# A change to a kernel

A Trainium2 kernel in raw Bass. Each change is traced through the code before it is run; then its result is given, and at the end why.

## The inputs

From the reference program:

~~~python
D_MODEL = 2048
BATCH = 1
SEQ = 256
DEPTH = 2
CHUNK = 64
N_MIXERS = 2
N_RET_LAYERS = (DEPTH + 1) // 2
N_SSD_LAYERS = DEPTH // 2
RMS_EPS = 1e-6
RET_HEAD_DK = 256
RET_HEADS = D_MODEL // RET_HEAD_DK
RET_QK = RET_HEADS * RET_HEAD_DK
RET_HEAD_DV = 2 * RET_HEAD_DK
RET_V = RET_HEADS * RET_HEAD_DV
RET_IN = 2 * RET_QK + 2 * RET_V
ROPE_BASE = 10000.0
GN_EPS = 1e-5
SSD_EXPAND = 2
SSD_D_INNER = SSD_EXPAND * D_MODEL
SSD_HEADDIM = 64
SSD_HEADS = SSD_D_INNER // SSD_HEADDIM
SSD_GROUPS = 8
SSD_HEADS_PER_GROUP = SSD_HEADS // SSD_GROUPS
SSD_STATE = 128
SSD_CONV_W = 4
SSD_CONV_DIM = SSD_D_INNER + 2 * SSD_GROUPS * SSD_STATE
SSD_IN = SSD_D_INNER + SSD_CONV_DIM + SSD_HEADS
SSD_NORM_GROUPS = SSD_GROUPS
D_FF = 4 * D_MODEL
kernel_name = "hybrid_retention_ssd_sandwich_trunk"
_drawn_inputs = setup_inputs
def setup_inputs(seed: int = 0) -> dict:
    key = jax.random.key(seed)
    ks = jax.random.split(key, 20)
    f32 = jnp.float32
    def nrm(k, shape, scale):
        return jax.random.normal(k, shape, f32) * scale
    def gain(k, shape):
        return 1.0 + 0.05 * jax.random.normal(k, shape, f32)
    x = jax.random.normal(ks[0], (BATCH, SEQ, D_MODEL), f32)
    norm_mix_pre = gain(ks[1], (DEPTH, D_MODEL))
    norm_mix_post = gain(ks[2], (DEPTH, D_MODEL))
    norm_ffn_pre = gain(ks[3], (DEPTH, D_MODEL))
    norm_ffn_post = gain(ks[4], (DEPTH, D_MODEL))
    ret_w_in = nrm(ks[5], (N_RET_LAYERS, D_MODEL, RET_IN), D_MODEL ** -0.5)
    ret_gn_w = gain(ks[6], (N_RET_LAYERS, RET_V))
    ret_w_out = nrm(ks[7], (N_RET_LAYERS, RET_V, D_MODEL), RET_V ** -0.5)
    ssd_w_in = nrm(ks[8], (N_SSD_LAYERS, D_MODEL, SSD_IN), D_MODEL ** -0.5)
    ssd_conv_w = nrm(ks[9], (N_SSD_LAYERS, SSD_CONV_W, SSD_CONV_DIM), SSD_CONV_W ** -0.5)
    ssd_conv_b = nrm(ks[10], (N_SSD_LAYERS, SSD_CONV_DIM), 0.02)
    dt0 = jnp.exp(jax.random.uniform(ks[11], (N_SSD_LAYERS, SSD_HEADS), f32,
                                     math.log(1e-3), math.log(1e-1)))
    ssd_dt_bias = dt0 + jnp.log(-jnp.expm1(-dt0))
    ssd_a_log = jnp.log(jax.random.uniform(ks[12], (N_SSD_LAYERS, SSD_HEADS), f32, 1.0, 16.0))
    ssd_d = gain(ks[13], (N_SSD_LAYERS, SSD_HEADS))
    ssd_norm_w = gain(ks[14], (N_SSD_LAYERS, SSD_D_INNER))
    ssd_w_out = nrm(ks[15], (N_SSD_LAYERS, SSD_D_INNER, D_MODEL), SSD_D_INNER ** -0.5)
    mlp_w_up = nrm(ks[16], (DEPTH, D_MODEL, D_FF), D_MODEL ** -0.5)
    mlp_w_down = nrm(ks[17], (DEPTH, D_FF, D_MODEL), D_FF ** -0.5)
    return {"x": x,
            "norm_mix_pre": norm_mix_pre, "norm_mix_post": norm_mix_post,
            "norm_ffn_pre": norm_ffn_pre, "norm_ffn_post": norm_ffn_post,
            "ret_w_in": ret_w_in, "ret_gn_w": ret_gn_w, "ret_w_out": ret_w_out,
            "ssd_w_in": ssd_w_in, "ssd_conv_w": ssd_conv_w, "ssd_conv_b": ssd_conv_b,
            "ssd_dt_bias": ssd_dt_bias, "ssd_a_log": ssd_a_log, "ssd_d": ssd_d,
            "ssd_norm_w": ssd_norm_w, "ssd_w_out": ssd_w_out,
            "mlp_w_up": mlp_w_up, "mlp_w_down": mlp_w_down}
def setup_inputs(seed=0):
    import zlib
    import numpy as np
    out = dict(_drawn_inputs(seed))
    spreads = {}
    factors = {'ssd_conv_b': 4.194, 'ssd_d': 3.108}
    for name, (base, spread) in spreads.items():
        noise = np.random.default_rng([zlib.crc32(name.encode()), seed]).standard_normal(out[name].shape)
        drawn = base * np.exp(spread * noise) if base else spread * noise
        out[name] = __import__('jax').numpy.asarray(drawn.astype(out[name].dtype))
    for name, factor in factors.items():
        out[name] = (out[name] * factor).astype(out[name].dtype)
    return out
~~~

## The kernel

This version passes the check below. Parts that the changes do not touch are left out, as marked.

~~~python
from contextlib import ExitStack
import numpy as np
import concourse.bass as bass
from concourse import mybir
ALU = mybir.AluOpType
ACT = mybir.ActivationFunctionType
AX_X = mybir.AxisListType.X
F32 = mybir.dt.float32
F32R = mybir.dt.float32r
BF16 = mybir.dt.bfloat16
P = 128
SEQ = 256
T = SEQ // P
D = 2048
KT = D // P
NB = 512
# ... lines 17 to 21 left out
NBANK = 4
DECAY_CHUNK = 64
HEADS = 8
DK = 256
DV = 512
PAIRS = HEADS // 2
INNER = 4096
GROUPS = 8
SHEADS = 64
HPG = SHEADS // GROUPS
HD = 64
TAPS = 4
CONV_KT = 48
FF_GROUPS = 4
RMS_EPS = 1e-6
# ... lines 37 to 50 stand in the diff
        self.full = turns * NBANK + (static + 1)
        self.turn = turns + static // NBANK
        self.static, self.turns = static, turns
    def __add__(self, n):
# ... lines 55 to 60 stand in the diff
    def next(self):
        self.n += 1
        return self.base + self.n
    def loop(self, i, per):
        self.start, self.per = self.base + self.n, per
        self.base, self.n = i * per + self.start, 0
    def end(self, times):
        assert self.n == self.per, (self.n, self.per)
        self.base, self.n = self.start + times * self.per, 0
def hybrid_trunk(nc, x, norm_mix_pre, norm_mix_post, norm_ffn_pre, norm_ffn_post, ret_w_in, ret_gn_w,
                 ret_w_out, ssd_w_in, ssd_conv_w, ssd_conv_b, ssd_dt_bias, ssd_a_log, ssd_d, ssd_norm_w,
                 ssd_w_out, mlp_w_up, mlp_w_down, rot_cos, rot_sin, ret_decay, masks, out):
    with ExitStack() as ctx:
        def sb(name, shape, dt=F32):
            return ctx.enter_context(nc.sbuf_tensor(name, shape, dt))
        def sem(name):
            return ctx.enter_context(nc.semaphore(name))
# ... lines 78 to 85 left out
        cols = sb("cols", [P, NCOLS])
        mask = sb("mask", [P, 3, P])
        ident, upto, after = mask[:, 0, :], mask[:, 1, :], mask[:, 2, :]
# ... lines 89 to 91 left out
        rstd = sb("rstd", [P, 8, T])
# ... lines 93 to 125 left out
        rows = part(10752, 4, P)
        acc = part(0, T, D)
        mw = part(4096, T, D)
        zt = part(8192, 2, 2, NB)
        wpost = part(10240, D)
# ... lines 131 to 154 left out
        gemm = ctx.enter_context(nc.psum_tensor("gemm", [P, 2, T, NB], F32))
        banks = ctx.enter_context(nc.psum_tensor("banks", [P, NBANK, NB], F32))
        raw_full = [sem(f"raw_full{i}") for i in range(RAW)]
        hi_ready, lo_ready, chunk_done = sem("hi_ready"), sem("lo_ready"), sem("chunk_done")
        drained = [sem(f"drained{i}") for i in range(2)]
# ... lines 160 to 169 stand in the diff
        head_rstd_ready, y_scaled = sem("head_rstd_ready"), sem("y_scaled")
        rms_cols_ready, ht_lo_ready = sem("rms_cols_ready"), sem("ht_lo_ready")
        conv_done = sem("conv_done")
        squared, acc_zero, mw_ready = sem("squared"), sem("acc_zero"), sem("mw_ready")
        dtw_hi_ready, dtw_lo_ready = sem("dtw_hi_ready"), sem("dtw_lo_ready")
        dt_abs, dt_exp, a_exp, da_ready = sem("dt_abs"), sem("dt_exp"), sem("a_exp"), sem("da_ready")
        woff_ready, conv_silu, bcg_ready = sem("woff_ready"), sem("conv_silu"), sem("bcg_ready")
        da_masked, m_done, x_ready, gated = sem("da_masked"), sem("m_done"), sem("x_ready"), sem("gated")
# ... lines 178 to 189 stand in the diff
            def load_unit(u, w, kt0, col):
                for c in range(CH):
                    free = u * CH + (c - RAW + 1)
                    if not isinstance(free, int) or free > 0:
                        sp.wait_ge(lo_ready, free)
                    sp.dma_start(w_raw[:, c % RAW, :, :],
                                 w[:, bass.ds(kt0 + CK * c, CK), bass.ds(col, NB)]
                                 ).then_inc(raw_full[c % RAW], 16)
            def load_pair(p):
                u = p * 6 + U_RET
                load_unit(u, w_in_v, 0, p * 512)
                if not isinstance(p, int):
                    f = Fill(F_RET + 3, (p - 1) * 3)
                    sp.wait_ge(consumed[f.bank], f.turn + 1)
# ... lines 204 to 210 left out
            def load_out(u0, w):
                for b in range(4):
                    for half in range(2):
                        load_unit(u0 + 2 * b + half, w, KT * half, NB * b)
            def load_mlp(u0, layer):
                with sp.Fori(0, FF_GROUPS) as g:
                    for j in range(4):
# ... lines 218 to 223 stand in the diff
                             ).then_inc(x_full[i], 16)
            load_pair(0)
            with sp.Fori(1, PAIRS) as p:
# ... lines 227 to 229 left out
            for k, col in enumerate((8192, 8704, 9216, 9728)):
                load_unit(U_SSD + k, w_si_v, 0, col)
            with sp.Fori(1, GROUPS + 1) as g1:
                load_unit(g1 * 2 + (U_SSD + 2), w_si_v, 0, g1 * NB + (INNER - NB))
                load_unit(g1 * 2 + (U_SSD + 3), w_si_v, 0, g1 * NB + (-NB))
# ... lines 235 to 241 stand in the diff
        @block.tensor
        def _(pe):
            def chunk(u, c, hi, lo, kt0, par, start, stop):
# ... lines 245 to 269 left out
            def unit(u, par, turn, hi=ut_hi, lo=ut_lo, kt0=0, start=True, stop=True, turned=False, before={}, after_={}):
                if start and (not isinstance(turn, int) or turn > 0):
                    pe.wait_ge(drained[par], turn * 4)
# ... lines 273 to 283 left out
            def free(f):
                if not isinstance(f.turn, int) or f.turn > 0:
                    pe.wait_ge(consumed[f.bank], f.turn)
            def turn_to_channels(f, src):
                free(f)
                for kk in range(2):
                    for t in range(T):
                        at = SEQ * kk + P * t
                        tr = pe.transpose(banks[:, f.bank, at:at + P], src(t, kk), ident)
                tr.then_inc(bank_full, 1)
            def norm_fill(phase, j):
# ... lines 295 to 310 stand in the diff
            def rms_fill(f, n, src):
                pe.wait_ge(rms_cols_ready, n)
                free(f)
# ... lines 314 to 325 stand in the diff
                    g = f + (2 * hh + mt)
                    free(g)
                    w = SEQ - P * mt
                    for k in range(2):
                        s_ = pe.matmul(banks[:, g.bank, 0:w], kt_[:, hh, k, P * mt:P * (mt + 1)],
                                       qt[:, hh, k, P * mt:SEQ], start=(k == 0), stop=(k == 1))
                    s_.then_inc(bank_full, 1)
            def values(p, fs, f, hh):
                for mt in range(T):
                    g = fs + (2 * hh + mt)
                    pe.wait_ge(consumed[g.bank], g.turn + 1)
                pe.wait_ge(drained[hh], (p * 3 + (B_RET + 1)) * 4 + 4)
                for t in range(T):
# ... lines 339 to 344 left out
                    v_.then_inc(bank_full, 1)
# ... lines 346 to 352 left out
            def pair_rest(p):
# ... lines 354 to 357 left out
                                              5: [lambda: scores(p, pair_fill(p, 0), 1)]})
                unit(u + 4, 0, b + 2)
                unit(u + 5, 1, b + 2, after_={1: [lambda: values(p, pair_fill(p, 0), pair_fill(p, 4), 0)],
# ... lines 361 to 367 stand in the diff
                pair_rest(p)
            def yt_wait(f):
                return [lambda: pe.wait_ge(consumed[f.bank], f.turn + 1)]
            def out_projection(u0, b0, tail0, tail1, waits0, waits1):
# ... lines 372 to 410 left out
            def dt_back():
# ... lines 412 to 415 left out
                for t in range(T):
                    tr = pe.transpose(banks[:, f.bank, SHEADS * t:SHEADS * (t + 1)],
                                      dt_t[0:SHEADS, P * t:P * (t + 1)], ident[0:SHEADS, 0:SHEADS])
                tr.then_inc(bank_full, 1)
            def decay_sums():
# ... lines 421 to 432 left out
            def group_seg(g, f, i):
                pe.wait_ge(da_masked, g * 4 + (i + 1))
                free(f + i)
                pe.matmul(banks[:, (f + i).bank, :], after, mm[:, i, :], start=True, stop=True
                          ).then_inc(bank_full, 1)
            def back_fills(g, f):
                pe.wait_ge(conv_silu, g * 2 + 10)
                for t in range(T):
# ... lines 441 to 444 left out
                    b_.then_inc(bank_full, 1)
            def group_y(g, f):
                pe.wait_ge(x_ready, g * 5 + 3)
                pe.wait_ge(m_done, g * 4 + 4)
                for t in range(T):
# ... lines 450 to 454 left out
                    y_.then_inc(bank_full, 1)
                free(f + 2)
                pe.matmul(banks[:, (f + 2).bank, :], cb[:, 1, :], xoff, start=True, stop=True
                          ).then_inc(bank_full, 1)
            def group_out(g, f):
                pe.wait_ge(group_scaled, g * 2 + 2)
                for i in range(2):
# ... lines 462 to 468 stand in the diff
                4: [lambda: group_cb(0, Fill(F_G0)), lambda: group_seg(0, Fill(F_G0 + 1), 0)],
                5: [lambda: group_seg(0, Fill(F_G0 + 1), 1)],
                6: [lambda: group_seg(0, Fill(F_G0 + 1), 2)],
                7: [lambda: group_seg(0, Fill(F_G0 + 1), 3)]})
            unit(U_SSD + 5, 1, B_SSD + 2, after_={6: [lambda: back_fills(0, Fill(F_G0 + 5))]})
            with pe.Fori(1, GROUPS) as g:
                def gf(idx):
                    return Fill(F_G1 + idx, (g - 1) * 3)
                unit_t(g * 2 + (U_SSD + 4), 0, g + (B_SSD + 2), after_={
                    2: [lambda: group_y(g - 1, gf(0))],
                    4: [lambda: group_cb(g, gf(3)), lambda: group_seg(g, gf(4), 0)],
                    5: [lambda: group_seg(g, gf(4), 1)],
# ... lines 481 to 491 stand in the diff
        @block.scalar
        def _(act):
            def slot(u, c):
# ... lines 495 to 508 left out
            def block_done(u):
                act.wait_ge(chunk_done, u * CH + CH)
            def split_fill(f, dst, k, col, ready):
                act.wait_ge(bank_full, f.full)
                if col is None:
                    act.activation(dst[:, bass.ds(k, 2), :].rearrange("p a b -> p (a b)"), banks[:, f.bank, :], ACT.Copy
                                   ).then_inc(ready, 1)
# ... lines 516 to 519 left out
                s_.then_inc(ready, 1)
            def square(src, t, total, n):
                if not isinstance(n, int) or n >= T:
                    act.wait_ge(squares_done, n - (T - 1))
                act.activation(junk[:, t, :], src, ACT.Square, accum_out=total).then_inc(squares_done, 1)
            def norm_hi(phase, j):
                split_fill(Fill(F_PHASE[phase] + j), ut_hi, 2 * j, COL_PRE[phase] + 2 * j, ut_hi_ready)
            def squares(phase, b):
# ... lines 528 to 534 stand in the diff
            def root(k):
                act.wait_ge(var_ready, k + 1)
                act.activation(std[:, k, :], var[:, k, :], ACT.Sqrt).then_inc(std_ready, 1)
# ... lines 538 to 565 stand in the diff
                act.dma_start(dst, src.to_broadcast([P, SHEADS])
                              ).then_inc(ssdc_full, 16)
            def load_wpost(src, f_or_u):
                act.wait_ge(chunk_done, f_or_u * CH)
# ... lines 570 to 576 stand in the diff
                block_done(u)
                act.wait_ge(rstd_ready, k + 1)
                for t in range(T):
                    act.activation(dst[:, t, :], gemm[:, par, t, :], func, scale=rstd[:, k, t:t + 1]
                                   ).then_inc(drained[par], 2)
# ... lines 582 to 607 left out
            def out_projection(u0, k, post, tail0, tail1):
                for b in range(4):
                    at = dict(tail0) if b == 0 else {0: [lambda b=b: square_block(u0 + 2 * b - 1, (b - 1) % 2, k, b - 1)]}
                    unit(u0 + 2 * b, at)
                    at = dict(tail1) if b == 0 else {}
# ... lines 613 to 617 left out
            def mlp(phase, u0, post):
                def hidden(g, j):
                    block_done(g * 8 + (u0 + j))
                    for i in range(2):
                        act.activation(zt[:, j % 2, i, :], gemm[:, j % 2, i, :], ACT.Relu).then_inc(drained[j % 2], 2)
# ... lines 623 to 627 left out
                def rest(g, last):
                    u = g * 8 + u0
                    for j in range(1, 5):
                        unit(u + j, {0: [lambda j=j: hidden(g, j - 1)], 2: [lambda j=j: hidden_hi(g, j - 1)]})
# ... lines 632 to 639 stand in the diff
                b_last = b0 + 4 * (FF_GROUPS - 1) + 2
                first_unit(phase, u0)
                with act.Fori(0, FF_GROUPS - 1) as g:
                    rest(g, False)
                    unit(g * 8 + (u0 + 8))
# ... lines 645 to 657 left out
            def exp_a():
                act.wait_ge(ssdc_full, 48)
                act.activation(a_bc, a_bc, ACT.Exp).then_inc(a_exp, 1)
            def exp_edges():
                f = Fill(F_DECAY)
                act.wait_ge(bank_full, f.full)
# ... lines 664 to 680 left out
            def group_root(g):
                act.wait_ge(group_var_ready, g + 1)
                act.activation(group_std[:, :], group_var[:, :], ACT.Sqrt).then_inc(group_std_ready, 1)
            def group_hi(g, f):
                for i in range(2):
                    split_fill(f + i, yt_hi, g * 4 + 2 * i, g * 4 + (COL_SN + 2 * i), yt_hi_ready)
# ... lines 687 to 705 left out
            def x_silu(g):
                return {3 + 2 * i: [lambda i=i: conv_out(g * 2 + 8, i, conv[:, 2 * i:2 * i + 2, :])] for i in range(2)}
            unit(U_SSD + 5, merged({0: [lambda: exp_seg(Fill(F_G0 + 1), 3)]}, x_silu(0)))
            with act.Fori(1, GROUPS) as g:
                def gf(idx):
                    return Fill(F_G1 + idx, (g - 1) * 3)
                u = g * 2 + (U_SSD + 4)
                unit(u, {0: [lambda: evacuate_block(u - 1, 1, sz, ACT.Silu, 4)],
                         5: [lambda: exp_seg(gf(4), 0)], 6: [lambda: exp_seg(gf(4), 1)],
# ... lines 715 to 725 stand in the diff
        def _(dve):
            steps = Steps()
            def slot(u, c):
# ... lines 729 to 739 left out
            def block_done(u):
                dve.wait_ge(chunk_done, u * CH + CH)
            def split_fill(f, hi, lo, k, col, ready, n):
                dve.wait_ge(ready, n)
                if col is None:
                    dve.tensor_tensor(lo[:, k:k + 2, :].rearrange("p a b -> p (a b)"), banks[:, f.bank, :],
                                      hi[:, k:k + 2, :].rearrange("p a b -> p (a b)").bitcast(F32),
                                      ALU.subtract).then_inc(consumed[f.bank], 1)
# ... lines 748 to 753 left out
                s_.then_inc(consumed[f.bank], 1)
            def norm_lo(phase, j):
                split_fill(Fill(F_PHASE[phase] + j), ut_hi, ut_lo, 2 * j, COL_PRE[phase] + 2 * j,
                           ut_hi_ready, 8 * phase + j + 1)
            def mean_square(k):
                n = steps.next()
                dve.tensor_reduce(var[:, k, :], ssq[:, k, :, :], AX_X, ALU.add).then_inc(dve_step, 1)
                dve.wait_ge(dve_step, n)
                dve.tensor_scalar(var[:, k, :], var[:, k, :], 1.0 / D, RMS_EPS, ALU.mult, ALU.add
                                  ).then_inc(var_ready, 1)
            def inverse(k):
                dve.wait_ge(std_ready, k + 1)
                dve.reciprocal(rstd[:, k, :], std[:, k, :]).then_inc(rstd_ready, 1)
            def pre_norm(phase):
                dve.wait_ge(squares_done, squares_before(2 * phase) + 8)
                mean_square(2 * phase)
                inverse(2 * phase)
                if phase % 2 == 1:
                    dve.wait_ge(rstd_ready, 2 * phase + 1)
                    n = steps.next()
# ... lines 774 to 809 stand in the diff
                dve.wait_ge(rstd_ready, k + 1)
                dve.tensor_copy(dst, rstd[:, k, :].unsqueeze(2).to_broadcast([P, T, P])).then_inc(rms_cols_ready, 1)
            def scale_tables():
                dve.wait_ge(rot_full, 32)
                f = Fill(F_ROW0)
                dve.wait_ge(bank_full, f.full)
                n = steps.next()
                dve.tensor_tensor(cos_t, cos_t, banks[:, f.bank, 0:SEQ], ALU.mult).then_inc(dve_step, 1)
                dve.tensor_tensor(sin_t, sin_t, banks[:, f.bank, 0:SEQ], ALU.mult).then_inc(consumed[f.bank], 1)
                dve.wait_ge(dve_step, n)
                dve.wait_ge(consumed[f.bank], f.turn + 1)
            def rotate(p, k):
# ... lines 822 to 824 left out
                for hh in range(2):
# ... lines 826 to 829 left out
                    r_.then_inc(drained[k], 2)
# ... lines 831 to 880 left out
            first_unit(0, U_RET)
            pair_rest(0)
            with dve.Fori(1, PAIRS) as p:
                steps.loop(p - 1, 8)
                unit(p * 6 + U_RET, pair_tail(p - 1))
# ... lines 886 to 906 stand in the diff
                    for i in range(2):
                        dve.wait_ge(ht_hi_ready, (g + (phase // 2) * FF_GROUPS) * 8 + (2 * j + i + 1))
                        k = 4 * j + 2 * i
# ... lines 910 to 912 left out
                def add_block(u, d):
                    block_done(u)
                    dve.wait_ge(acc_zero, phase // 2 + 1)
                    for t in range(T):
                        a = acc[:, t, NB * d:NB * (d + 1)]
                        dve.scalar_tensor_tensor(out=a, in0=gemm[:, d % 2, t, :], scalar=inv_ms[:, phase // 2, t:t + 1],
                                                 in1=a, op0=ALU.mult, op1=ALU.add).then_inc(drained[d % 2], 2)
                def rest(g):
                    u = g * 8 + u0
                    for j in range(1, 5):
# ... lines 923 to 936 stand in the diff
                dve.tensor_tensor(yt_lo[:, 28:32, :].rearrange("p a b -> p (a b)"), dt_raw.rearrange("p a b -> p (a b)"),
                                  yt_hi[:, 28:32, :].rearrange("p a b -> p (a b)").bitcast(F32), ALU.subtract
                                  ).then_inc(dtw_lo_ready, 1)
            def chained(make):
                n = steps.next()
                make().then_inc(dve_step, 1)
                dve.wait_ge(dve_step, n)
            def dt_input():
                f = Fill(F_DT_BACK)
                dve.wait_ge(bank_full, f.full)
                dve.wait_ge(rstd_ready, 5)
                dve.wait_ge(ssdc_full, 48)
# ... lines 949 to 951 left out
                s_.then_inc(consumed[f.bank], 1)
                dve.wait_ge(consumed[f.bank], f.turn + 1)
# ... lines 954 to 1055 left out
            def group_lo(g, f):
                for i in range(2):
                    split_fill(f + i, yt_hi, yt_lo, g * 4 + 2 * i, g * 4 + (COL_SN + 2 * i),
                               yt_hi_ready, g * 2 + (16 + i + 1))
# ... lines 1060 to 1083 left out
            with dve.Fori(1, GROUPS) as g:
                steps.loop(g - 1, 13)
                def gf(idx):
                    return Fill(F_G1 + idx, (g - 1) * 3)
                u = g * 2 + (U_SSD + 4)
                unit(u, {3: [lambda: gather_y(g - 1, gf(0))],
                         5: [lambda: mask_cb(gf(3))]})
                unit(u + 1, merged(x_conv(g), {
                    0: [lambda: weigh_scores(gf(4), gf(3), 0),
# ... lines 1093 to 1113 stand in the diff
                    pool.wait_ge(drained[k], (p * 3 + B_RET) * 4 + 2 * (hh + 1))
                    for i in range(2):
                        pool.tensor_tensor(dst[:, hh, i, :], rot_a[:, hh, SEQ * i:SEQ * (i + 1)],
                                           rot_b[:, hh, SEQ * (1 - i):SEQ * (2 - i)], (ALU.subtract, ALU.add)[i]
                                           ).then_inc(rot_done, 1)
            def heads_scale(p):
                pool.wait_ge(head_rstd_ready, p + 1)
                for i in range(4):
                    if i % 2 == 0:
                        f = Fill(F_RET + 4 + i, p * 3)
                        pool.wait_ge(consumed[f.bank], f.turn + 1)
                        f = f + 1
                        pool.wait_ge(consumed[f.bank], f.turn + 1)
                    y = sg[:, i // 2, i % 2, :]
                    pool.tensor_tensor(y, y, head_rstd[:, i:i + 1].to_broadcast([P, NB]), ALU.mult).then_inc(y_scaled, 1)
            with pool.Fori(0, PAIRS) as p:
# ... lines 1130 to 1137 stand in the diff
                        for i in range(2):
                            pool.wait_ge(drained[j % 2], (g * 4 + (b0 + j // 2)) * 4 + 2 * (i + 1))
                            z = zt[:, j % 2, i, :]
                            pool.tensor_tensor(z, z, z, ALU.mult).then_inc(squared, 1)
                pool.wait_ge(wpost_full, 16 * (phase + 1))
                for d in range(4):
                    for t in range(T):
                        pool.wait_ge(drained[d % 2], (b0 + 14 + d // 2) * 4 + 2 * (t + 1))
# ... lines 1146 to 1151 stand in the diff
            def mask_da(g):
                for i in range(4):
                    t, q = i // 2, i % 2
                    pool.tensor_tensor(mm[:, i, :].rearrange("p (a b) -> p a b", a=4),
                                       upto.unsqueeze(1).to_broadcast([P, 4, P]),
                                       da[:, t, bass.ds(g * HPG + 4 * q, 4)].unsqueeze(2).to_broadcast([P, 4, P]),
                                       ALU.mult).then_inc(da_masked, 1)
            def x_products(g, back):
# ... lines 1160 to 1163 left out
                for t in range(T):
                    f = back + t
                    pool.wait_ge(consumed[f.bank], f.turn + 1)
# ... lines 1167 to 1173 left out
            def gate(g, f):
# ... lines 1175 to 1181 left out
                pool.tensor_tensor(yy[:, 1, :], yy[:, 1, :], sz[:, 1, :], ALU.mult).then_inc(gated, 1)
            def group_scale(g):
                pool.wait_ge(group_rstd_ready, g + 1)
                for t in range(T):
                    pool.tensor_tensor(yy[:, t, :], yy[:, t, :], group_rstd[:, t:t + 1].to_broadcast([P, NB]),
                                       ALU.mult).then_inc(group_scaled, 1)
# ... lines 1188 to 1193 left out
            with pool.Fori(1, GROUPS) as g:
                def gf(idx):
                    return Fill(F_G1 + idx, (g - 1) * 3)
# ... lines 1197 to 1199 left out
                pool.wait_ge(bank_full, gf(2).full)
                mask_da(g)
                gate(g - 1, gf(0))
                steps.end(GROUPS - 1)
                group_scale(g - 1)
            x_products(7, Fill(F_GTAIL - 2))
# ... lines 1206 to 1211 stand in the diff
_OUTS = [((1, SEQ, D), "float32")]
def _constants():
    f32 = np.float32
# ... lines 1215 to 1224 left out
    masks = np.stack([i[:, None] == i[None, :], i[:, None] <= i[None, :], i[:, None] > i[None, :]], axis=1)
# ... lines 1226 to 1231 left out
def kernel(**inputs):
# ... lines 1233 to 1239 left out
    for name, a in named:
        arrays[f"in_{name}_dram"] = a
        args.append(nc.dram_tensor(f"in_{name}_dram", a.shape, _mybir.dt.from_np(a.dtype), kind="ExternalInput").ap())
    for i, (shape, dtype) in enumerate(_OUTS):
        dt = _mybir.dt.from_np(_np.dtype(dtype))
        args.append(nc.dram_tensor(f"out_{i}_dram", shape, dt, kind="ExternalOutput").ap())
# ... lines 1246 to 1249 left out
~~~

## The check

Each version is built for the chip and then run in the instruction-level simulator with its race detector on. The run must end, and the outputs must be finite and agree with the reference within bounds. A version can fail by a data race, a semaphore race, a deadlock, NaN or inf, wrong values, a read of memory that it has not written, or a refusal by the build. The simulator fills memory that was never written with NaN and refuses most reads of bytes that still belong to an earlier tile. The race detector takes semaphore waits and drains, with what follows from them, as order. Queue order serves between TensorE's matmuls and transposes, except in the row-tile case below; on another engine it does not order a compute instruction's write after an earlier compute instruction's read, whatever the distance. It also counts as data races, when nothing orders them, two engines on one PSUM bank and 32-partition quadrant, reads included; two matmuls from different row tiles of one tiling mode into one bank and quadrant; and two Pool instructions in which different Q7 cores both read or both write the same 16 partitions, the cores being counted from each operand's start partition. A wait on an engine's compute instruction covers its earlier compute instructions. Most reads of SBUF or PSUM bytes last written under another tensor's name are refused, padding included.

## Change 1, to the kernel above

~~~diff
--- before.py
+++ after.py
@@ -37,14 +37,25 @@
 GN_EPS = 1e-5
 U_RET, U_RET_OUT, U_MLP0, U_SSD, U_SSD_OUT, U_MLP1, U_END = 0, 24, 32, 64, 84, 92, 124
 B_RET, B_RET_OUT, B_MLP0, B_SSD, B_SSD_OUT, B_MLP1 = 0, 12, 14, 30, 40, 42
-F_COLS, F_PHASE0, F_ROW0, F_RET, F_PHASE1, F_PHASE2 = 0, 1, 9, 10, 58, 66
-F_DT, F_DT_BACK, F_ROW2, F_DECAY, F_G0, F_G1, F_GTAIL, F_PHASE3 = 74, 75, 76, 77, 78, 85, 169, 174
+F_PHASE0 = 0
+F_ROW0 = F_PHASE0 + 8
+F_RET = F_ROW0 + 1
+F_PHASE1 = F_RET + 12 * PAIRS
+F_PHASE2 = F_PHASE1 + 8
+F_DT = F_PHASE2 + 8
+F_DT_BACK, F_ROW2, F_DECAY = F_DT + 1, F_DT + 2, F_DT + 3
+F_G0 = F_DECAY + 1
+F_G1 = F_G0 + 7
+F_GTAIL = F_G1 + 12 * (GROUPS - 1)
+F_PHASE3 = F_GTAIL + 5
 F_PHASE = (F_PHASE0, F_PHASE1, F_PHASE2, F_PHASE3)
-COL_PRE = (0, 32, 16, 48)
+COL_FFN = 32
+COL_PRE = (0, COL_FFN, 16, COL_FFN + 16)
 COL_GN = 64
 COL_SN = 96
 COL_CONV = 128
 NCOLS = COL_CONV + (TAPS + 1) * CONV_KT
+CONST_LOADS = 6
 class Fill:
     def __init__(self, static, turns=0):
         self.bank = static % NBANK
@@ -55,6 +66,15 @@
         return Fill(self.static + n, self.turns)
 def squares_before(k):
     return 8 * k + (2 * GROUPS if k > 4 else 0)
+def residual_source(k, b, t, drained, mw_ready):
+    if k % 4 == 1:
+        return drained[b % 2], 4 * ((B_RET_OUT if k == 1 else B_SSD_OUT) + b // 2) + 2 * (t + 1)
+    return mw_ready, 8 * (k // 4) + 2 * b + t + 1
+def pool_from(k):
+    return 5 if k == 7 else 2
+def residual_counts(k, j):
+    f = pool_from(k)
+    return ((2 + 8) * (k // 2) + j + 1 + min(j + 1, f), (8 - 2) * (k // 2) + max(j + 1 - f, 0))
 class Steps:
     def __init__(self):
         self.base, self.n = 0, 0
@@ -160,10 +180,11 @@
         bank_full = sem("bank_full")
         consumed = [sem(f"consumed{i}") for i in range(NBANK)]
         x_full = [sem(f"x_full{i}") for i in range(4)]
-        const_full, rot_full, ssdc_full = sem("const_full"), sem("rot_full"), sem("ssdc_full")
+        pre_full, mask_full, const_full, cols_full, cols_ready = sem("pre_full"), sem("mask_full"), sem("const_full"), sem("cols_full"), sem("cols_ready")
+        rot_full, ssdc_full = sem("rot_full"), sem("ssdc_full")
         decay_full, wpost_full, dtw_full = sem("decay_full"), sem("wpost_full"), sem("dtw_full")
         ut_hi_ready, yt_hi_ready, ht_hi_ready = sem("ut_hi_ready"), sem("yt_hi_ready"), sem("ht_hi_ready")
-        h_ready, squares_done = sem("h_ready"), sem("squares_done")
+        h_dve_ready, h_pool_ready, squares_done = sem("h_dve_ready"), sem("h_pool_ready"), sem("squares_done")
         var_ready, std_ready, rstd_ready = sem("var_ready"), sem("std_ready"), sem("rstd_ready")
         dve_step, pool_step = sem("dve_step"), sem("pool_step")
         rot_done, head_var_ready, head_std_ready = sem("rot_done"), sem("head_var_ready"), sem("head_std_ready")
@@ -178,12 +199,31 @@
         group_var_ready = sem("group_var_ready")
         group_std_ready, group_rstd_ready = sem("group_std_ready"), sem("group_rstd_ready")
         group_scaled, out_done = sem("group_scaled"), sem("out_done")
+        def residual_half(engine, k, j, t):
+            ready, n = residual_source(k, j // 2, t, drained, mw_ready)
+            engine.wait_ge(ready, n)
+            c = slice(SEQ * j, SEQ * (j + 1))
+            if engine is nc.gpsimd:
+                n = pool_steps.next()
+                engine.tensor_tensor(mw[:, t, c], mw[:, t, c], rstd[:, k, t:t + 1].to_broadcast([P, SEQ]), ALU.mult
+                                     ).then_inc(pool_step, 1)
+                engine.wait_ge(pool_step, n)
+                engine.tensor_tensor(h[:, t, c], h[:, t, c], mw[:, t, c], ALU.add).then_inc(h_pool_ready, 1)
+            else:
+                engine.scalar_tensor_tensor(out=h[:, t, c], in0=mw[:, t, c], scalar=rstd[:, k, t:t + 1], in1=h[:, t, c],
+                                            op0=ALU.mult, op1=ALU.add).then_inc(h_dve_ready, 1)
+        def wait_h(engine, k, j):
+            n_dve, n_pool = residual_counts(k, j)
+            engine.wait_ge(h_dve_ready, n_dve)
+            if n_pool > 0:
+                engine.wait_ge(h_pool_ready, n_pool)
         w_in_v = ret_w_in[0].rearrange("(k p) n -> p k n", p=P)
         w_ro_v = ret_w_out[0].rearrange("(k p) n -> p k n", p=P)
         w_si_v = ssd_w_in[0].rearrange("(k p) n -> p k n", p=P)
         w_so_v = ssd_w_out[0].rearrange("(k p) n -> p k n", p=P)
         w_up_v = [mlp_w_up[i].rearrange("(k p) n -> p k n", p=P) for i in range(2)]
         w_dn_v = [mlp_w_down[i].rearrange("(k p) n -> p k n", p=P) for i in range(2)]
+        pool_steps = Steps()
         block = ctx.enter_context(nc.Block())
         @block.sync
         def _(sp):
@@ -218,6 +258,7 @@
                         load_unit(g * 8 + (u0 + j), w_up_v[layer], 0, g * 2048 + NB * j)
                     for j in range(4):
                         load_unit(g * 8 + (u0 + 4 + j), w_dn_v[layer], g * KT, NB * j)
+            sp.dma_start(mask[:, :, :], masks.rearrange("p (a b) -> p a b", a=3)).then_inc(mask_full, 16)
             for i in range(4):
                 sp.dma_start(h[:, :, NB * i:NB * (i + 1)],
                              x[0].rearrange("(t p) d -> p t d", p=P)[:, :, NB * i:NB * (i + 1)]
@@ -235,7 +276,7 @@
             load_out(U_SSD_OUT, w_so_v)
             load_mlp(U_MLP1, 1)
             for i in range(4):
-                sp.wait_ge(h_ready, 24 + 2 * (i + 1))
+                wait_h(sp, 7, 2 * i + 1)
                 sp.dma_start(out[0].rearrange("(t p) d -> p t d", p=P)[:, :, NB * i:NB * (i + 1)],
                              h[:, :, NB * i:NB * (i + 1)]).then_inc(out_done, 16)
             sp.wait_ge(out_done, 64)
@@ -295,16 +336,28 @@
                 if phase == 0:
                     pe.wait_ge(x_full[j // 2], 16)
                 else:
-                    pe.wait_ge(h_ready, 8 * (phase - 1) + 2 * (j // 2) + 2)
+                    wait_h(pe, 2 * phase - 1, j)
                 turn_to_channels(Fill(F_PHASE[phase] + j),
                                  lambda t, kk: h[:, t, P * (2 * j + kk):P * (2 * j + kk + 1)])
             def ut_ready(phase, j):
                 f = Fill(F_PHASE[phase] + j)
                 pe.wait_ge(consumed[f.bank], f.turn + 1)
+            def columns(loaded, n_loaded, parts):
+                pe.wait_ge(loaded, n_loaded)
+                at = 0
+                for i, n in enumerate(parts):
+                    tr = pe.transpose(gemm[:, 1, 0, at:at + n], rows[0:n, i, :], ident[0:n, 0:n])
+                    at += n
+                tr.then_inc(cols_full, 1)
             def first_unit(phase, u, turn, more={}):
-                for j in range(3):
+                for j in range(2):
                     norm_fill(phase, j)
+                if phase == 0:
+                    columns(pre_full, 16, (COL_FFN,))
                 aft = {c: [lambda c=c: norm_fill(phase, c + 3)] for c in range(5)}
+                aft[0].insert(0, lambda: norm_fill(phase, 2))
+                if phase == 0:
+                    aft[2] += [lambda: pe.wait_ge(cols_ready, 1), lambda: columns(const_full, 16 * CONST_LOADS, (128, 96, 96, 48))]
                 for c, fs in more.items():
                     aft[c] = aft.get(c, []) + list(fs)
                 unit_t(u, 0, turn, before={c: [lambda c=c: ut_ready(phase, c)] for c in range(CH)}, after_=aft)
@@ -314,12 +367,6 @@
                 for t in range(T):
                     tr = pe.transpose(banks[:, f.bank, P * t:P * (t + 1)], src[:, t, :], ident)
                 tr.then_inc(bank_full, 1)
-            pe.wait_ge(const_full, 16 * 10)
-            at = 0
-            for i, n in enumerate((128, 96, 96, 48)):
-                tr = pe.transpose(banks[:, 0, at:at + n], rows[0:n, i, :], ident[0:n, 0:n])
-                at += n
-            tr.then_inc(bank_full, 1)
             def scores(p, f, hh):
                 pe.wait_ge(rot_done, p * 8 + (4 + 2 * (hh + 1)))
                 for mt in range(T):
@@ -361,7 +408,9 @@
                                               3: [lambda: values(p, pair_fill(p, 0), pair_fill(p, 4), 1)]})
             def pair_tail(p):
                 return {5: [lambda: heads_out(pair_fill(p, 8), p, 0)], 7: [lambda: heads_out(pair_fill(p, 8), p, 1)]}
+            pe.wait_ge(mask_full, 16)
             first_unit(0, U_RET, B_RET)
+            pe.wait_ge(cols_ready, 2)
             pair_rest(0)
             with pe.Fori(1, PAIRS) as p:
                 unit_t(p * 6 + U_RET, 0, p * 3 + B_RET, after_=pair_tail(p - 1))
@@ -462,7 +511,7 @@
                     turn_to_channels(f + i, lambda t, kk: yy[:, t, P * (2 * i + kk):P * (2 * i + kk + 1)])
             first_unit(2, U_SSD, B_SSD, {6: [dt_product]})
             unit_t(U_SSD + 1, 1, B_SSD, after_={0: [dt_back], 1: [lambda: rms_fill(Fill(F_ROW2), 2, rms_cols2)],
-                                                6: [decay_sums]})
+                                                7: [decay_sums]})
             unit_t(U_SSD + 2, 0, B_SSD + 1)
             unit_t(U_SSD + 3, 1, B_SSD + 1)
             unit_t(U_SSD + 4, 0, B_SSD + 2, after_={
@@ -481,11 +530,11 @@
                     6: [lambda: group_seg(g, gf(4), 2)],
                     7: [lambda: group_seg(g, gf(4), 3)]})
                 unit(g * 2 + (U_SSD + 5), 1, g + (B_SSD + 2), after_={
-                    2: [lambda: group_out(g - 1, gf(8))],
+                    4: [lambda: group_out(g - 1, gf(8))],
                     6: [lambda: back_fills(g, gf(10))]})
             out_projection(
                 U_SSD_OUT, B_SSD_OUT, {2: [lambda: group_y(7, Fill(F_GTAIL))]},
-                {2: [lambda: group_out(7, Fill(F_GTAIL + 3))]},
+                {4: [lambda: group_out(7, Fill(F_GTAIL + 3))]},
                 {0: [w for j in range(2) for w in yt_wait(Fill(F_G1 + 72 + 8 + j))]},
                 {6 + j: yt_wait(Fill(F_GTAIL + 3 + j)) for j in range(2)})
             mlp(3, U_MLP1, B_MLP1)
@@ -528,7 +577,7 @@
                 if phase == 0:
                     act.wait_ge(x_full[b], 16)
                 else:
-                    act.wait_ge(h_ready, 8 * (phase - 1) + 2 * b + 2)
+                    wait_h(act, 2 * phase - 1, 2 * b + 1)
                 for t in range(T):
                     square(h[:, t, NB * b:NB * (b + 1)], t, ssq[:, 2 * phase, t, b:b + 1],
                            squares_before(2 * phase) + 2 * b + t)
@@ -538,28 +587,25 @@
             def first_unit(phase, u, more={}):
                 if phase > 0:
                     root(2 * phase - 1)
-                for j in range(3):
+                for j in range(2):
                     norm_hi(phase, j)
-                at = {c: [lambda c=c: norm_hi(phase, c + 3)] for c in range(5)}
+                at = {c: [lambda c=c: norm_hi(phase, c + 2)] for c in range(6)}
                 for b, c in enumerate((1, 3, 4, 5)):
                     at.setdefault(c, []).append(lambda b=b: squares(phase, b))
                 at.setdefault(7, []).append(lambda: root(2 * phase))
                 for c, fs in more.items():
                     at[c] = list(fs) + at.get(c, [])
                 unit(u, at)
-            for i, (src, n) in enumerate((
-                    (norm_mix_pre.rearrange("l (k c) -> (l k) c", c=P), 32),
-                    (norm_ffn_pre.rearrange("l (k c) -> (l k) c", c=P), 32),
-                    (ret_gn_w.rearrange("l (k c) -> (l k) c", c=P), 32),
-                    (ssd_norm_w.rearrange("l (k c) -> (l k) c", c=P), 32))):
-                act.dma_start(rows[32 * i:32 * (i + 1), 0, :], src).then_inc(const_full, 16)
-            conv_rows = ssd_conv_w[0].rearrange("a (k c) -> a k c", c=P)
-            for i in range(TAPS):
-                act.dma_start(rows[CONV_KT * (i % 2):CONV_KT * (i % 2 + 1), 1 + i // 2, :], conv_rows[i]
+            for i, (src, loaded) in enumerate(((norm_mix_pre, pre_full), (norm_ffn_pre, const_full),
+                                               (ret_gn_w, const_full), (ssd_norm_w, const_full))):
+                act.dma_start(rows[32 * i:32 * (i + 1), 0, :], src.rearrange("l (k c) -> (l k) c", c=P)
+                              ).then_inc(loaded, 16)
+            taps = ssd_conv_w[0].rearrange("a (k c) -> (a k) c", c=P)
+            for i in range(2):
+                act.dma_start(rows[0:2 * CONV_KT, 1 + i, :], taps[2 * CONV_KT * i:2 * CONV_KT * (i + 1), :]
                               ).then_inc(const_full, 16)
             act.dma_start(rows[0:CONV_KT, 3, :], ssd_conv_b.rearrange("l (k c) -> (l k) c", c=P)
                           ).then_inc(const_full, 16)
-            act.dma_start(mask[:, :, :], masks.rearrange("p (a b) -> p a b", a=3)).then_inc(const_full, 16)
             act.dma_start(cos_t, rot_cos[:, :]).then_inc(rot_full, 16)
             act.dma_start(sin_t, rot_sin[:, :]).then_inc(rot_full, 16)
             for dst, src in ((d_bc, ssd_d), (a_bc, ssd_a_log), (dtb_bc, ssd_dt_bias)):
@@ -570,7 +616,7 @@
                 act.dma_start(wpost, src.to_broadcast([P, D])).then_inc(wpost_full, 16)
             for c in range(LEAD):
                 slot(-1, CH - LEAD + c)
-            act.wait_ge(consumed[0], 1)
+            act.wait_ge(cols_ready, 1)
             def pair_fill(p, idx):
                 return Fill(F_RET + idx, p * 3)
             def evacuate_block(u, par, dst, func, k):
@@ -632,8 +678,8 @@
                     for j in range(1, 4):
                         unit(u + 4 + j, {2: [lambda j=j: square_acc(j - 1)]} if last else {})
                 def square_acc(d):
-                    act.wait_ge(drained[d % 2], (b_last + d // 2) * 4 + 4)
                     for t in range(T):
+                        act.wait_ge(drained[d % 2], (b_last + d // 2) * 4 + 2 * (t + 1))
                         square(acc[:, t, NB * d:NB * (d + 1)], t, ssq[:, 2 * phase + 1, t, d:d + 1],
                                squares_before(2 * phase + 1) + 2 * d + t)
                 b0 = B_MLP0 if phase == 1 else B_MLP1
@@ -715,11 +761,11 @@
                          7: [lambda: exp_seg(gf(4), 2), lambda: group_square(g - 1)]})
                 unit(u + 1, merged({0: [lambda: exp_seg(gf(4), 3)]}, {
                     1: [lambda: group_root(g - 1)],
-                    3: [lambda: group_hi(g - 1, gf(8))]}, x_silu(g)))
+                    5: [lambda: group_hi(g - 1, gf(8))]}, x_silu(g)))
             out_projection(U_SSD_OUT, 5, norm_mix_post[1:2, :], {
                 0: [lambda: evacuate_block(U_SSD + 19, 1, sz, ACT.Silu, 4)],
                 7: [lambda: group_square(7)]},
-                {1: [lambda: group_root(7)], 3: [lambda: group_hi(7, Fill(F_GTAIL + 3))]})
+                {1: [lambda: group_root(7)], 5: [lambda: group_hi(7, Fill(F_GTAIL + 3))]})
             mlp(3, U_MLP1, norm_ffn_post[1:2, :])
             root(7)
         @block.vector
@@ -774,36 +820,43 @@
                     r = rstd[:, 2 * phase, :]
                     dve.tensor_tensor(inv_ms[:, phase // 2, :], r, r, ALU.mult).then_inc(dve_step, 1)
                     dve.wait_ge(dve_step, n)
-            def residual(k, b):
-                dve.wait_ge(rstd_ready, k + 1)
-                for t in range(T):
-                    hb = h[:, t, NB * b:NB * (b + 1)]
-                    dve.scalar_tensor_tensor(out=hb, in0=mw[:, t, NB * b:NB * (b + 1)], scalar=rstd[:, k, t:t + 1],
-                                             in1=hb, op0=ALU.mult, op1=ALU.add).then_inc(h_ready, 1)
-            def first_unit(phase, u, more={}):
+            def residual(k, j):
+                if j == 0:
+                    dve.wait_ge(rstd_ready, k + 1)
+                for t in range(2 if j < pool_from(k) else 1):
+                    residual_half(dve, k, j, t)
+            def post_norm(k):
+                dve.wait_ge(squares_done, squares_before(k) + 8)
+                mean_square(k)
+                inverse(k)
+            def first_unit(phase, u, more={}, late=()):
+                at = {c: [lambda c=c: norm_lo(phase, c + 2)] for c in range(6)}
                 if phase > 0:
-                    mean_square(2 * phase - 1)
-                    inverse(2 * phase - 1)
-                    residual(2 * phase - 1, 0)
-                norm_lo(phase, 0)
-                if phase > 0:
-                    residual(2 * phase - 1, 1)
-                norm_lo(phase, 1)
-                norm_lo(phase, 2)
-                at = {c: [lambda c=c: norm_lo(phase, c + 3)] for c in range(5)}
-                if phase > 0:
-                    at[0].append(lambda: residual(2 * phase - 1, 2))
-                    at[2].append(lambda: residual(2 * phase - 1, 3))
+                    k = 2 * phase - 1
+                    post_norm(k)
+                    residual(k, 0)
+                    residual(k, 1)
+                    norm_lo(phase, 0)
+                    residual(k, 2)
+                    residual(k, 3)
+                    norm_lo(phase, 1)
+                    at[0] += [lambda: residual(k, 4), lambda: residual(k, 5)] + list(late)
+                    at[1] += [lambda: residual(k, 6), lambda: residual(k, 7)]
+                else:
+                    norm_lo(phase, 0)
+                    norm_lo(phase, 1)
+                    at[4].append(lambda: copy_columns(1, COL_FFN, NCOLS))
                 at.setdefault(7, []).append(lambda: pre_norm(phase))
                 for c, fs in more.items():
                     at[c] = list(fs) + at.get(c, [])
                 unit(u, at)
+            def copy_columns(n, a, b):
+                dve.wait_ge(cols_full, n + 1)
+                dve.tensor_copy(cols[:, a:b], gemm[:, 1, 0, a:b]).then_inc(cols_ready, 1)
+                dve.wait_ge(cols_ready, n + 1)
             for c in range(LEAD):
                 slot(-1, CH - LEAD + c)
-            dve.wait_ge(bank_full, 1)
-            dve.tensor_copy(cols[:, 0:COL_CONV], banks[:, 0, 0:COL_CONV])
-            dve.tensor_copy(cols[:, COL_CONV:NCOLS], banks[:, 0, COL_CONV:NCOLS]).then_inc(consumed[0], 1)
-            dve.wait_ge(consumed[0], 1)
+            copy_columns(0, 0, COL_FFN)
             def pair_fill(p, idx):
                 return Fill(F_RET + idx, p * 3)
             def spread_rms(k, dst):
@@ -886,21 +939,22 @@
                 heads_lo(p - 1, 1)
                 pair_rest(p)
                 steps.end(PAIRS - 1)
+            def weigh_tile(par, b, n, t):
+                dve.wait_ge(squares_done, squares_before(1 if n == 1 else 5) + 2 * b + t + 1)
+                dve.tensor_tensor(mw[:, t, NB * b:NB * (b + 1)], gemm[:, par, t, :],
+                                  wpost[:, NB * b:NB * (b + 1)], ALU.mult).then_inc(drained[par], 2)
             def weigh_block(u, par, b, n):
                 block_done(u)
-                dve.wait_ge(squares_done, squares_before(1 if n == 1 else 5) + 2 * b + 2)
                 dve.wait_ge(wpost_full, 16 * n)
                 for t in range(T):
-                    dve.tensor_tensor(mw[:, t, NB * b:NB * (b + 1)], gemm[:, par, t, :],
-                                      wpost[:, NB * b:NB * (b + 1)], ALU.mult).then_inc(drained[par], 2)
+                    weigh_tile(par, b, n, t)
             def out_projection(u0, b0, n, tail0, tail1):
                 for b in range(4):
                     at = dict(tail0) if b == 0 else {0: [lambda b=b: weigh_block(u0 + 2 * b - 1, (b - 1) % 2, b - 1, n)]}
                     unit(u0 + 2 * b, at)
                     unit(u0 + 2 * b + 1, tail1 if b == 0 else {})
-                weigh_block(u0 + 7, 1, 3, n)
-                for par in range(2):
-                    dve.wait_ge(drained[par], 4 * (b0 + 2))
+                block_done(u0 + 7)
+                weigh_tile(1, 3, n, 0)
             out_projection(U_RET_OUT, B_RET_OUT, 1, pair_tail(3), {0: [lambda: heads_lo(3, 1)]})
             def mlp(phase, u0, b0):
                 def hidden_lo(g, j):
@@ -923,14 +977,12 @@
                         unit(u + j, {3: [lambda j=j: hidden_lo(g, j - 1)]})
                     for j in range(1, 4):
                         unit(u + 4 + j, {0: [lambda j=j: add_block(u + 3 + j, j - 1)]})
-                first_unit(phase, u0)
+                first_unit(phase, u0, late=[lambda: weigh_tile(1, 3, phase, 1)])
                 with dve.Fori(0, FF_GROUPS - 1) as g:
                     rest(g)
                     unit(g * 8 + (u0 + 8), {0: [lambda: add_block(g * 8 + (u0 + 7), 3)]})
                 rest(FF_GROUPS - 1)
                 add_block(u0 + 31, 3)
-                dve.wait_ge(squares_done, squares_before(2 * phase + 1) + 8)
-                dve.wait_ge(mw_ready, (phase // 2 + 1) * 8)
             mlp(1, U_MLP0, B_MLP0)
             def dt_lo():
                 dve.wait_ge(dtw_hi_ready, 1)
@@ -1093,21 +1145,20 @@
                         lambda: weigh_scores(gf(4), gf(3), 1), lambda: group_variance(g - 1)],
                     1: [lambda: weigh_scores(gf(4), gf(3), 2), lambda: weigh_scores(gf(4), gf(3), 3),
                         lambda: group_inverse(g - 1)],
-                    3: [lambda: group_lo(g - 1, gf(8))],
+                    5: [lambda: group_lo(g - 1, gf(8))],
                     7: [lambda: x_back(gf(10))]}))
                 steps.end(GROUPS - 1)
             out_projection(U_SSD_OUT, B_SSD_OUT, 3, {
                 3: [lambda: gather_y(7, Fill(F_GTAIL))]},
                 {0: [lambda: group_variance(7)], 1: [lambda: group_inverse(7)],
-                 3: [lambda: group_lo(7, Fill(F_GTAIL + 3))]})
+                 5: [lambda: group_lo(7, Fill(F_GTAIL + 3))]})
             mlp(3, U_MLP1, B_MLP1)
-            mean_square(7)
-            inverse(7)
-            for b in range(4):
-                residual(7, b)
+            post_norm(7)
+            for j in range(8):
+                residual(7, j)
         @block.gpsimd
         def _(pool):
-            steps = Steps()
+            steps = pool_steps
             def rotate_add(p, k):
                 dst = (qt, kt_)[k]
                 for hh in range(2):
@@ -1130,8 +1181,12 @@
                 rotate_add(p, 0)
                 rotate_add(p, 1)
                 heads_scale(p)
+            def residual(k):
+                pool.wait_ge(rstd_ready, k + 1)
+                for j in range(pool_from(k), 8):
+                    residual_half(pool, k, j, 1)
             def mlp(phase, u0, b0):
-                pool.wait_ge(h_ready, 8 * phase)
+                residual(2 * phase - 1)
                 pool.memset(acc, 0.0).then_inc(acc_zero, 1)
                 with pool.Fori(0, FF_GROUPS) as g:
                     for j in range(4):
@@ -1146,6 +1201,7 @@
                         c = slice(NB * d, NB * (d + 1))
                         pool.tensor_tensor(mw[:, t, c], acc[:, t, c], wpost[:, c], ALU.mult).then_inc(mw_ready, 1)
             mlp(1, U_MLP0, B_MLP0)
+            residual(3)
             def copy_bc(g):
                 pool.tensor_copy(bcg[:, 0, :], bt[:, g, :])
                 pool.tensor_copy(bcg[:, 1, :], ct[:, g, :]).then_inc(bcg_ready, 1)
@@ -1206,6 +1262,7 @@
             gate(7, Fill(F_GTAIL))
             group_scale(7)
             mlp(3, U_MLP1, B_MLP1)
+            residual(7)
 _INS = ["x", "norm_mix_pre", "norm_mix_post", "norm_ffn_pre", "norm_ffn_post", "ret_w_in", "ret_gn_w", "ret_w_out",
         "ssd_w_in", "ssd_conv_w", "ssd_conv_b", "ssd_dt_bias", "ssd_a_log", "ssd_d", "ssd_norm_w", "ssd_w_out",
         "mlp_w_up", "mlp_w_down"]
~~~

### Trace

1. Hunks in order.
 - Fill constants: `F_COLS` goes, so every later F drops by one; `COL_FFN` and `CONST_LOADS = 6` are added.
 - `residual_source`, `pool_from` and `residual_counts` are added.
 - Semaphores: `pre_full`, `mask_full`, `cols_full`, `cols_ready` are added; `h_ready` becomes `h_dve_ready` and `h_pool_ready`.
 - `residual_half`, `wait_h` and a shared `pool_steps` are added.
 - SP: loads `mask`, and stores the output on `wait_h`.
 - PE: `columns` into `gemm[:, 1, 0]`, two early norm fills instead of three, `decay_sums` 6→7, `group_out` 2→4.
 - ACT: new load list, norm_hi at c+2, `square_acc` waits per t, `group_hi` 3→5.
 - DVE: residual in halves, `copy_columns`, a late `weigh_tile`, some waits removed, `group_lo` 3→5.
 - Pool: takes part of each residual.

2. Fill numbers. F_PHASE0..F_PHASE3 evaluate to 0, 57, 65, 173; F_ROW0=8, F_RET=9, F_DT=73, F_G0=77, F_G1=84, F_GTAIL=168. Each is the old number minus 1. The removed fill raised `bank_full` once and `consumed[0]` once. With `full = static+1` and `turn = static // 4`, the counts stay consistent. The loop stride of 12 stays a multiple of 4. The printed uses all go through `Fill`, so the shift is uniform.

3. Column loads. `const_full` gets ffn, gn, ssd_norm, two taps and the conv bias: 6 × 16 = `16 * CONST_LOADS`. `pre_full` gets one load of 16. Taps: `(a k) c` has 192 rows; rows 0:96 hold taps 0 and 1, rows 96:192 taps 2 and 3. That is the same layout as the old `CONV_KT * (i % 2)` placement. The widths 128+96+96+48 = 368 = NCOLS.

4. Can the columns collide in `gemm[:, 1, 0]`? The first transpose group writes 0:32, and DVE reads it after `cols_full` 1. The second group rewrites from 0, but PE first does `pe.wait_ge(cols_ready, 1)`. DVE copies 32:368 after `cols_full` 2. The first matmul on parity 1 is U_RET+1, with turn 0 and thus no `drained` wait; `pe.wait_ge(cols_ready, 2)` before `pair_rest(0)` closes that. The K=32 and K=128 groups are separated by the same `cols_ready` wait. `norm_hi` of phase 0 reads columns 0..15, inside the first copy. Later readers of COL_GN and up follow a fill that PE issues after `cols_ready` 2.

5. Deadlock in the first unit? PE issues fills 0 and 1, then chunk 0, fills 2 and 3, chunk 1, fill 4, and so on. DVE needs fill 2 at c=0, which needs chunk 0, whose slot was made in the lead loop. At c=4, DVE runs norm_lo(6) (fill 6, after chunk 3), then the copy, whose transposes follow chunk 2. The mask load is ahead of the x loads on SP. Every wait points backwards.

6. Residual counts. For k=1, 3, 5, `pool_from` is 2: DVE does 2+2+6 = 10 and Pool 6, matching `(2 + 8)` and `(8 - 2)`. At k=1, j=2 the wait is DVE 5, Pool 1; at j=7 it is 10 and 6. For k=7, f=5: DVE 10+3 = 13 on a base of 30, Pool 3 on 18. The SP store for i=2 (j=5) waits DVE 41, Pool 19: DVE halves 0..4 twice plus half 5 once, and Pool half 5. Right.

7. Sources of `mw`. For k=1, `drained[b % 2]` at 4·(12 + b//2) + 2(t+1): b=3, t=0 gives 54, t=1 gives 56 on drained[1]. DVE's tile (3,0) precedes the first unit; DVE for j=6 and 7 does only t=0. Pool at j=6 waits 56, raised by the `late` tile at c=0. Does that tile wait on Pool j=6? It follows norm_lo(2) and residual 5, needing only fill 2 and Pool j=2, so no cycle. PE's next parity 1 unit waits 14·4 = 56, after the late read.
 For k=3 the wait is `mw_ready` 2b+t+1, and for k=7 plus 8. Pool's write order d, then t, matches.

8. Removed waits. `drained[par] >= 4*(b0+2)` guarded DVE's own `mw` read; `residual_half` now waits per tile. The `squares_done` wait reappears in `post_norm`. The `mw_ready` wait moved into `residual_half`. Pool's `h_ready, 8 * phase` before `memset(acc)` is replaced by `rstd_ready` plus drained[1] at 56, which puts it after block_done(u0+7), the squares and DVE's earlier work.

9. ACT and DVE on one PSUM bank? `weigh_tile` waits `squares_before + 2b + t + 1`, so ACT's square of that t is complete. The other t of the pair is another 2 KiB bank. `square_acc` waits (b_last + d//2)·4 + 2(t+1), where `add_block` raises 2 per t: tile-exact.

10. Pool's new work. It multiplies `mw` in place, waits `pool_step`, then adds into `h`. Both are SBUF `tensor_tensor` ops with the same partitions in every operand, so no Q7 core crosses another's; the Trainium skill asks for a semaphore only where a different core wrote the partitions. `steps = pool_steps` keeps one counter; the residual calls lie outside Pool's loops, so `base` is an integer there. Pool's later `mw` writes follow PE's `wait_h`, later chunks, and `drained`: ordered.
 `if engine is nc.gpsimd` relies on the block handing over the same engine object; otherwise Pool would take the `else` branch and `h_pool_ready` would never rise. The printed lines do not decide this.

11. The late tile reads `wpost`. The next load waits `chunk_done` at a whole unit; its call is left out. From unit u0+1 on it follows chunk 7 of the first unit, thus norm_lo(7) at c=5, after the late tile.
 SSD buffers sharing bytes with `mw` are defined in left-out lines. PE's wait for Pool j=7 comes before fill 7, hence before the first SSD unit ends, which orders any writer behind that unit.

12. Group moves. Fill `gf(8)` is issued after chunk 4, with hi and lo at 5 and `back_fills` at 6: fill order 8, 9, 10 is kept. ACT's second x_silu and group_hi both sit at 5, before PE's need after chunk 6. For the tail, chunk 6 waits the yt fills produced at 5: satisfiable. `decay_sums` at 7 stays behind ROW2 and ahead of F_G0; its consumers' positions are left out.

13. `mask` users on Pool and DVE are reached through PE's `mask_full` wait and later fills.

14. No fault follows from the printed lines. The riskiest access is Pool's read of `mw[:, 1, 1536:2048]`, which DVE writes late; the `residual_source` wait of 56 on drained[1] closes it. Residual risk lies in the engine identity test and the unseen aliases. The forecast is a pass.

Verdict before the run: it passes the check (chance of passing: 75 in 100).

### Result

The version passed the check.

## Why change 1 passed

A near version failed with a semaphore race:

~~~text
SemaphoreRace: PE (I-2181) waits for semaphore $119 const_full >= 16, which can be met by Activation (I-13056) (incremented it to 16) and also by Activation (I-13061) (incremented it to 96): on hardware the wait may pass after either.
~~~

From that version to this one:

~~~diff
--- before.py
+++ after.py
@@ -56,5 +56,5 @@
 COL_CONV = 128
 NCOLS = COL_CONV + (TAPS + 1) * CONV_KT
-CONST_LOADS = 7
+CONST_LOADS = 6
 class Fill:
     def __init__(self, static, turns=0):
@@ -181,5 +181,5 @@
         consumed = [sem(f"consumed{i}") for i in range(NBANK)]
         x_full = [sem(f"x_full{i}") for i in range(4)]
-        mask_full, const_full, cols_full, cols_ready = sem("mask_full"), sem("const_full"), sem("cols_full"), sem("cols_ready")
+        pre_full, mask_full, const_full, cols_full, cols_ready = sem("pre_full"), sem("mask_full"), sem("const_full"), sem("cols_full"), sem("cols_ready")
         rot_full, ssdc_full = sem("rot_full"), sem("ssdc_full")
         decay_full, wpost_full, dtw_full = sem("decay_full"), sem("wpost_full"), sem("dtw_full")
@@ -343,6 +343,6 @@
                 f = Fill(F_PHASE[phase] + j)
                 pe.wait_ge(consumed[f.bank], f.turn + 1)
-            def columns(loads, parts):
-                pe.wait_ge(const_full, loads)
+            def columns(loaded, n_loaded, parts):
+                pe.wait_ge(loaded, n_loaded)
                 at = 0
                 for i, n in enumerate(parts):
@@ -354,9 +354,9 @@
                     norm_fill(phase, j)
                 if phase == 0:
-                    columns(16, (COL_FFN,))
+                    columns(pre_full, 16, (COL_FFN,))
                 aft = {c: [lambda c=c: norm_fill(phase, c + 3)] for c in range(5)}
                 aft[0].insert(0, lambda: norm_fill(phase, 2))
                 if phase == 0:
-                    aft[2] += [lambda: pe.wait_ge(cols_ready, 1), lambda: columns(16 * CONST_LOADS, (128, 96, 96, 48))]
+                    aft[2] += [lambda: pe.wait_ge(cols_ready, 1), lambda: columns(const_full, 16 * CONST_LOADS, (128, 96, 96, 48))]
                 for c, fs in more.items():
                     aft[c] = aft.get(c, []) + list(fs)
@@ -597,11 +597,8 @@
                     at[c] = list(fs) + at.get(c, [])
                 unit(u, at)
-            for i, (src, n) in enumerate((
-                    (norm_mix_pre.rearrange("l (k c) -> (l k) c", c=P), 32),
-                    (norm_ffn_pre.rearrange("l (k c) -> (l k) c", c=P), 32),
-                    (ret_gn_w.rearrange("l (k c) -> (l k) c", c=P), 32),
-                    (ssd_norm_w.rearrange("l (k c) -> (l k) c", c=P), 32))):
-                act.dma_start(rows[32 * i:32 * (i + 1), 0, :], src).then_inc(const_full, 16)
-            conv_rows = ssd_conv_w[0].rearrange("a (k c) -> a k c", c=P)
+            for i, (src, loaded) in enumerate(((norm_mix_pre, pre_full), (norm_ffn_pre, const_full),
+                                               (ret_gn_w, const_full), (ssd_norm_w, const_full))):
+                act.dma_start(rows[32 * i:32 * (i + 1), 0, :], src.rearrange("l (k c) -> (l k) c", c=P)
+                              ).then_inc(loaded, 16)
             taps = ssd_conv_w[0].rearrange("a (k c) -> (a k) c", c=P)
             for i in range(2):
~~~

The place most easily broken is the early column load. PE now transposes the `norm_mix_pre` rows before it waits for the other constants, so it needs a wait that no load unordered against both the wait and this one load can help meet. `columns(pre_full, 16, (COL_FFN,))` gives that: `pre_full` receives a single `then_inc(loaded, 16)`, so 16 means that those rows landed.

The near version waited `const_full >= 16` for the same purpose, while all seven loads, `CONST_LOADS = 7`, raised `const_full` by 16 each. The message says the wait "can be met by Activation (I-13056)" and also by I-13061; these are likely the first and a later constant load. Any load could lift the count to 16 while the `norm_mix_pre` rows were still in flight. The Trainium skill's DMA page gives the rule: DMAs from one issuing engine do not complete in FIFO order, and early increments of another DMA can fill a shared count.

The remaining six loads keep `const_full`, and their wait is for the total, `16 * CONST_LOADS` = 96, which no subset can reach. Reuse of `gemm[:, 1, 0]` is held by `pe.wait_ge(cols_ready, 1)` and `pe.wait_ge(cols_ready, 2)`.

On a chip. No chip run of this version is shown, and a pass in the simulator leaves that open.

The trace in hindsight. The forecast was right. Step 3 decided it by counting one load on `pre_full` and six on `const_full`, though it did not ask whether a wait below a total could be met by another load. Step 4 closed the bank reuse.

Step 13 cites no line. For the printed call of `mask_da(g)` in Pool's loop, `pool.wait_ge(bank_full, gf(2).full)` stands just before it and bears the step out; the users on DVE and any use ahead of that loop are in left-out lines, so there the step rested on a guess.

Steps 11 and 12 rest on left-out lines for the `wpost` load, the SSD buffers and the `decay_sums` consumers. The pass settles, for the simulator, the doubt in step 10 over `engine is nc.gpsimd` and the one in step 14 over the unseen aliases.

To carry over. When a change makes an engine wait for one of several DMA loads earlier than the rest, check that every other increment of the awaited semaphore is ordered after the wait or after the increments that the wait counts; without such an order, a wait on a shared count is safe only at the total of the loads that can be in flight by then.
